# A change to a kernel

A Trainium2 kernel in raw Bass. Each change is traced through the code before it is run; then its result is given, and at the end why.

## The inputs

From the reference program:

~~~python
D_MODEL = 1024
BATCH = 1
SEQ = 512
DEPTH = 1
ATTN_WIDTH = D_MODEL // 2
ATTN_HEAD_DIM = 64
ATTN_QK_DIM = ATTN_HEAD_DIM // 2
ATTN_HEADS = ATTN_WIDTH // ATTN_HEAD_DIM
POOL_WIDTH = D_MODEL // 4
POOL_WINDOWS = (2, 4, 8, 16)
POOL_GROUPS = len(POOL_WINDOWS)
POOL_GROUP_DIM = POOL_WIDTH // POOL_GROUPS
CONV_WIDTH = D_MODEL // 4
CONV_GROUPS = 4
CONV_K = 3
MIX_WIDTH = ATTN_WIDTH + POOL_WIDTH + CONV_WIDTH
IN_WIDTH = 3 * ATTN_WIDTH + POOL_WIDTH + 3 * CONV_WIDTH
D_FF = ((8 * D_MODEL // 3 + 255) // 256) * 256
Q_BLOCK = 128
EPS = 1e-6
N_MEM = 256
BLOCK = 128
FOX_HEADS = 8
FOX_HD = 64
SWA_HEADS = 8
SWA_KV_HEADS = 2
SWA_HD = 64
WINDOW = 128
MEM_HEADS = 4
MEM_HD = 128
N_BRANCH = 3
PEER_HEADS = 8
N_KEYS = 128
N_EXPERTS = N_KEYS * N_KEYS
PEER_QD = 256
PEER_TOPK = 16
PEER_CHUNK = 128
NEG_INF = -1e30
FOX_W = FOX_HEADS * FOX_HD
SWA_W = SWA_HEADS * SWA_HD
SWA_KV_W = SWA_KV_HEADS * SWA_HD
MEM_W = MEM_HEADS * MEM_HD
_drawn_inputs = setup_inputs
def setup_inputs(seed=0):
    out = dict(first_inputs(seed))
    for name, value in second_inputs(seed + 1).items():
        if name != "x":
            out[name + "_2"] = value
    return out
def setup_inputs(seed=0):
    import zlib
    import numpy as np
    out = dict(_drawn_inputs(seed))
    spreads = {}
    factors = {'lambda_q1': 8.0,
     'lambda_k1': 8.0,
     'lambda_q2': 5.238,
     'lambda_k2': 8.0,
     'norm1_g_2': 5.862,
     'b_gate_2': 8.0,
     'fox_q_g_2': 8.0,
     'fox_k_g_2': 8.0,
     'swa_q_g_2': 8.0,
     'swa_k_g_2': 8.0,
     'swa_sinks_2': 37.2,
     'mem_norm_g_2': 8.0,
     'mem_q_g_2': 8.0,
     'mem_k_g_2': 8.0,
     'norm2_g_2': 40.035}
    for name, (base, spread) in spreads.items():
        noise = np.random.default_rng([zlib.crc32(name.encode()), seed]).standard_normal(out[name].shape)
        drawn = base * np.exp(spread * noise) if base else spread * noise
        out[name] = jnp.asarray(drawn.astype(out[name].dtype))
    for name, factor in factors.items():
        out[name] = (out[name] * factor).astype(out[name].dtype)
    return out
~~~

## The kernel

This version passes the check below. Parts that the changes do not touch are left out, as marked.

~~~python
from contextlib import ExitStack
import concourse.bass as bass
from concourse import mybir
P = 128
T = 512
QT = T // P
D = 1024
KD = D // P
DFF = 2816
FT = DFF // P
FFN_GROUPS = (8, 8, 6)
HEADS = 8
# ... lines 13 to 15 left out
KEYS = 128
TOPK = 16
# ... lines 18 to 20 left out
SLAB = 2048
PARTS = 4
PART = SLAB // PARTS
N_ADA = 6 * D // 256
ADA_FIRST = 8
ADA_LATER_AT = 10
N_MID = 93
# ... lines 28 to 37 stand in the diff
I32 = mybir.dt.int32
ALU = mybir.AluOpType
ACT = mybir.ActivationFunctionType
AX = mybir.AxisListType.X
# ... lines 42 to 50 left out
TABLES = [("ident", 128), ("mean_all", 128), ("mean_64", 128), ("mean_128", 128), ("distance", 896),
          ("pool_recip", 1024), ("causal", 128), ("upto", 512), ("swa_distance", 256), ("swa_mask", 256), ("iota", 128),
          ("iota16", 16)]
TABLE_AT = {}
N_TABLE = 0
# ... lines 56 to 62 stand in the diff
        self.count = {}
# ... lines 64 to 72 stand in the diff
        def sem(name):
            return ctx.enter_context(nc.semaphore(name))
        X = sb("X", [P, KD, T])
        A_hi = sb("A_hi", [P, KD, T], F32R)
        A_lo = sb("A_lo", [P, KD, T], F32R)
        with nc.sbuf_tensor("B_plain", [P, KD, T], F32) as B_plain:
            pass
        B_hi = sb("B_hi", [P, KD, T], F32R)
        with nc.sbuf_tensor("B_lo_plain", [P, KD, T], F32) as B_lo_plain:
            pass
        B_lo = sb("B_lo", [P, KD, T], F32R)
        raw = sb("raw", [P, 2, SLAB])
        with nc.sbuf_tensor("W_plain", [P, 4, SLAB], F32) as W_plain:
            pass
# ... lines 87 to 92 stand in the diff
        mod = sb("mod", [P, 48])
        gs = sb("gs", [P, 2, KD])
        small = sb("small", [P, 56])
# ... lines 96 to 102 stand in the diff
                size *= n
            v = arena[:, start:start + size]
            if len(shape) == 2:
                v = v.rearrange("p (a b) -> p a b", b=shape[1])
            if len(shape) == 3:
                v = v.rearrange("p (a b c) -> p a b c", b=shape[1], c=shape[2])
            return v
        ident, mean_all, mean_64, mean_128 = (tab[:, i * P:(i + 1) * P] for i in range(4))
# ... lines 111 to 124 left out
        upto = at(16384, 512)
# ... lines 126 to 139 left out
        rest_a = at(7168, 2, KEYS)
        cand = at(7424, 2, 256)
        cand_rest = at(7936, 256)
        iota16 = at(8192, TOPK)
# ... lines 144 to 167 stand in the diff
        lin_ready = [sem(f"lin_ready{i}") for i in range(4)]
        lin_free = [sem(f"lin_free{i}") for i in range(4)]
        work_ready = [sem(f"work_ready{i}") for i in range(2)]
# ... lines 171 to 191 left out
        hot_ready, hot_used = sem("hot_ready"), sem("hot_used")
        g_copied, g_stored = sem("g_copied"), [sem("g_stored0"), sem("g_stored1")]
        pair_loaded = [sem("pair_loaded0"), sem("pair_loaded1")]
        gelu_stored = [sem("gelu_stored0"), sem("gelu_stored1")]
# ... lines 196 to 201 stand in the diff
            "ffn": (X, T, lambda k: gs[:, 1, k:k + 1], lambda k: mod[:, 24 + k:25 + k], "A"),
            "final": (X, T, lambda k: c_("g_final", k), None, None),
            "second": (X, T, lambda k: c_("g_norm1", k), None, "A"),
            "mem": (mem_t, MEM, lambda k: c_("g_mem", k), None, "B"),
# ... lines 206 to 253 left out
        def _(sp):
            base = N_ADA + N_MID + PAIRS
            sp.dma_start(c_row, cols_in[:, N_COLS:N_COLS + D]).then_inc(c_loaded, 16)
            for s in range(2):
                sp.dma_start(raw[:, s, :], stream[s, :, :]).then_inc(slab_loaded[s], 16)
            sp.dma_start(X[:, :, :], x_in.rearrange("(k p) t -> p k t", p=P)).then_inc(const_loaded, 16)
            for s in range(4):
                sp.dma_start(W_plain[:, s, :], stream[2 + s, :, :]).then_inc(ada_loaded[s], 16)
            def load_slab(n, place):
                sp.dma_start(raw[:, place, :], stream[n, :, :]).then_inc(slab_loaded[place], 16)
            for s in range(6, ADA_FIRST + 2):
                sp.wait_ge(ada_used, s - 5 if s < ADA_FIRST else s - 1)
                load_slab(s, s % 2)
            for s in range(2, ADA_LATER_AT):
                sp.wait_ge(slab_split, s - 1)
                load_slab(ADA_FIRST + s, s % 2)
            for s in range(ADA_FIRST, N_ADA + 2):
                if s < ADA_FIRST + 2:
                    sp.wait_ge(slab_split, ADA_LATER_AT - 1 + s - ADA_FIRST)
                else:
                    sp.wait_ge(ada_used, s - 1)
                load_slab(ADA_LATER_AT + s, s % 2)
            tail = (base - N_ADA) % 2
            with sp.Fori(N_ADA + ADA_LATER_AT + 2, base - tail - 1, 2) as s:
                for j in range(2):
                    sp.wait_ge(slab_split, s + (j - 1 - N_ADA))
                    sp.dma_start(raw[:, j, :], stream[s + j, :, :]).then_inc(slab_loaded[j], 16)
            for s in range(base - tail, base):
                sp.wait_ge(slab_split, s - 1 - N_ADA)
                sp.dma_start(raw[:, s % 2, :], stream[s, :, :]).then_inc(slab_loaded[s % 2], 16)
            def value_slab(s, j):
                slot = (base + j) % 2
                sp.wait_ge(slab_split, s + (j + base - N_ADA - 1))
                sp.dma_start(raw[:, slot, :], stream[s + (base + j), :, :]).then_inc(slab_loaded[slot], 16)
            def pair(s, j):
                if isinstance(s, int):
                    sp.wait_ge(g_stored[j], 8 * GB)
                    sp.wait_ge(g_stored[1 - j], 8 * GB)
# ... lines 292 to 298 stand in the diff
            for j in range(2):
                value_slab(0, j)
            for j in range(2):
                pair(0, j)
            with sp.Fori(2, PAIRS - 1, 2) as s:
# ... lines 304 to 322 stand in the diff
                    pool.wait_ge(slab_used, s + (j - 1))
                def high(part):
                    cols = slice(PART * part, PART * part + PART)
                    pool.tensor_copy(W_hi[:, j, cols], raw[:, j, cols]).then_inc(slab_half, 1)
                def low(part):
                    cols = slice(PART * part, PART * part + PART)
                    pool.wait_ge(slab_half, s * PARTS + (PARTS * j + part + 1))
# ... lines 330 to 336 left out
                low(PARTS - 1).then_inc(slab_split, 1)
            pool.memset(zero[:, :], 0.0).then_inc(zero_ready, 1)
# ... lines 339 to 344 left out
            for s in range(ADA_FIRST, N_ADA):
                pool.wait_ge(slab_loaded[s % 2], 8 * (s - s % 2 + ADA_LATER_AT - 4) + 16)
                w = ada_rows(raw[:, s % 2, :])
                pool.tensor_tensor(w, w, c_rows, ALU.mult).then_inc(ada_times_c, 1)
# ... lines 349 to 359 stand in the diff
            at_ = {"slab": 0, "lin": 0, "work": 0, "turn": 0, "values": 0}
            ready_in = [0, 0, 0, 0]
            mm = pe.matmul
# ... lines 363 to 375 left out
            def slab_done(last):
                tile_signal.append((slab_used, at_["slab"]))
                last.then_inc(slab_used, 1)
# ... lines 379 to 390 left out
            def slab():
                s = at_["slab"]
                at_["slab"] += 1
                pe.wait_ge(slab_split, s + 1)
# ... lines 395 to 402 left out
            def w_tile(slot, a, n=P):
                return W_hi[:, slot, a:a + n], W_lo[:, slot, a:a + n]
            def act_tile(which, k, a=0, n=T):
                hi, lo = (A_hi, A_lo) if which == "A" else (B_hi, B_lo)
                return hi[:, k, a:a + n], lo[:, k, a:a + n]
            def features_on_partitions(which, n_slabs, kts=KD, n=T, beside=iter(())):
                for _ in range(n_slabs):
                    slot = slab()
# ... lines 411 to 416 left out
            def behind_split(which, ks=range(KD), waits=range(KD), n_slabs=1, stride=256):
                slots = [slab() for _ in range(n_slabs)]
                per_slab = stride // P
                banks = [lin() for _ in range(n_slabs * per_slab)]
                for k in ks:
                    if k in waits:
                        take(lo_ready)
                    for i, b in enumerate(banks):
                        lh, ll = w_tile(slots[i // per_slab], stride * k + P * (i % per_slab))
                        rh, rl = act_tile(which, k)
# ... lines 427 to 433 left out
                                tile_signal.append((slab_used, at_["slab"] - n_slabs + 1 + i // per_slab))
                                last.then_inc(slab_used, 1)
            def tokens_on_partitions(which, n_slabs, blocks, first=0, width=256, beside=iter(())):
                for _ in range(n_slabs):
                    if width == 256:
                        slot = slab()
                    else:
                        slot = (N_ADA + at_["slab"] - 1) % 2
# ... lines 442 to 467 left out
            def attention(kind):
# ... lines 469 to 486 left out
                            queries, keys_ = act_tile("B", h // 2, P * q, P), act_tile("A", h // 2)
# ... lines 488 to 504 left out
                def values(u):
# ... lines 506 to 521 left out
                    for i in range(2 * per_head * q, 2 * per_head * (q + 1)):
# ... lines 523 to 527 left out
                        to = bank[gate["bank"]][:, :]
                        (lh, ll), (rh, rl) = w_tile(gate["slot"], 256 * k + P * (m % 2)), act_tile("A", k)
# ... lines 530 to 585 left out
            for br in BRANCHES:
# ... lines 587 to 592 left out
                        lin_done(product(bank[b][:, 0:HEADS], [(act_tile("A", k, P * q, P),
                                                                (wf_hi[:, k, :], wf_lo[:, k, :]))
                                                               for k in range(KD)]), b)
                    stage()
                elif br == "swa":
                    slot = slab()
                    b = lin()
                    lin_done(product(bank[b][:, :], [(w_tile(slot, 256 * k), act_tile("A", k))
                                                     for k in range(KD)]), b)
# ... lines 602 to 616 left out
                slot = slab()
                for m in range(4):
                    b = lin()
                    last = product(bank[b][:, :], [(w_tile(slot, 512 * k + P * m), act_tile("B", k))
                                                   for k in range(4)])
# ... lines 622 to 633 left out
            def u_half(s, odd, j, before=N_MID, token=None):
                slot = (N_ADA + before + odd + (s if isinstance(s, int) else 0)) % 2
# ... lines 636 to 646 stand in the diff
                        token(k)
            def u_slabs(first, n):
                for s in range(first, first + n):
                    for j in range(2):
                        u_half(s, 0, j)
            for h in range(HEADS):
# ... lines 653 to 657 left out
                for q in range(QT):
# ... lines 659 to 664 left out
                    if q in (1, 2):
                        u_half(h, 0, q - 1, before=at_["slab"] - h)
# ... lines 667 to 711 stand in the diff
            outputs_of(PAIRS - 2, 1, final=True)
        @block.scalar
        def _(act):
# ... lines 715 to 717 left out
            def step(ins):
                own[0] += 1
                ins.then_inc(act_step, 1)
                act.wait_ge(act_step, own[0])
            def stage_end():
                act.drain().then_inc(act_stage, 1)
                take(dve_stage)
            def load(to, name):
                a, b = TABLE_AT[name]
                act.dma_start(to, tables_in[:, a:b]).then_inc(table_loaded, 16)
# ... lines 728 to 759 left out
            def norm(name):
                src, n, _, shift, to = NORMS[name]
# ... lines 762 to 792 left out
            def attention(kind):
# ... lines 794 to 800 left out
                for u in range(len(us) + 3):
                    if u < len(us):
                        h, q = us[u]
                        w = P * (a["k1"](q) - a["k0"](q))
                        for p in range(a["parts"]):
# ... lines 806 to 814 left out
                            act.activation(p_place(kind, u, p, turn0)[:, 0:w], L_SLOTS[kind][i % places][:, 0:w],
                                           ACT.Exp, scale=-1.0, bias=small[:, 24 + i % places:25 + i % places],
                                           accum_out=small[:, 28 + i % 4:29 + i % 4]).then_inc(exp_ready, 1)
# ... lines 818 to 987 left out
            act.drain().then_inc(act_stage, 1)
            take(dve_stage)
            act.dma_start(keys.rearrange("p i k -> p (i k)"), keys_in).then_inc(table_loaded, 16)
# ... lines 991 to 994 left out
            act.drain().then_inc(act_stage, 1)
            def gelus(s, odd=0, tokens=None):
                p = (s + odd) % 2 if isinstance(s, int) else odd % 2
                out_ = gelu_out[:, 2 * p:2 * p + 2, :]
                for j in range(2):
                    if tokens:
                        tokens(j)
                    if j == 0:
                        act.wait_ge(a_ready, s + (odd + 1))
                        if not isinstance(s, int) or s >= 2:
                            act.wait_ge(gelu_stored[p], s * 8 + (odd - p) * 8)
# ... lines 1006 to 1015 stand in the diff
                    n = w + QT * (h - 1) - 1
                    act.wait_ge(work_ready[n % 2], n // 2 + 1)
                for half in range(2):
                    copy_to(peer_q[:, h % 2, half, :])
                gelus(h)
            at_["work"] += QT * HEADS
            take(small_ready)
            act.activation(eq[:, 512:1024], eq[:, 0:512], ACT.Exp).then_inc(small_done, 1)
# ... lines 1024 to 1030 stand in the diff
                act.activation(picks_t[:, :, P * q:P * q + P],
                               bank[6 + n % 2][:, 0:3 * P].rearrange("p (i t) -> p i t", i=3), ACT.Copy)\
# ... lines 1033 to 1045 stand in the diff
                            j = per_half * half + 4 * i
                            act.wait_ge(hot_used, t + (GT * q + j + 8))
                            act.activation(stage[:, :, bass.ds(t + j, 4)],
                                           bank[4 + j // 4 % 2][:, :].rearrange("p (t e) -> p e t", t=4), ACT.Copy)\
                                .then_inc(g_copied, 4)
                    for odd in range(2):
                        gelus(s, first + odd, lambda j: tokens(2 * odd + j))
# ... lines 1053 to 1071 stand in the diff
            at_ = {"tile": 0, "work": 0, "turn": 0, "exp": 0, "normed": 0}
            own = [0]
            def step(ins):
                own[0] += 1
                ins.then_inc(dve_step, 1)
                dve.wait_ge(dve_step, own[0])
            def stage_end():
                dve.drain().then_inc(dve_stage, 1)
                take(act_stage)
# ... lines 1081 to 1097 left out
            def rest(k, source, to, first, n=T, followed=True):
                take(hi_ready)
                hi, lo = (A_hi, A_lo) if to == "A" else (B_hi, B_lo)
# ... lines 1101 to 1106 left out
            def norm(name, before=None):
                src, n, gain, shift, to = NORMS[name]
# ... lines 1109 to 1111 left out
                hi, lo = (A_hi, A_lo) if to == "A" else (B_hi, B_lo)
# ... lines 1113 to 1151 left out
            def attention(kind):
# ... lines 1153 to 1156 left out
                def logits(u):
# ... lines 1158 to 1167 left out
                    for p in range(a["parts"]):
# ... lines 1169 to 1175 left out
                        first, times = 3.0e38, -1.0
# ... lines 1177 to 1180 left out
                        elif kind == "swa":
                            bias, first = swa_bias[:, h % 2, 256 - w:256], small[:, 48 + h:49 + h]
# ... lines 1183 to 1187 left out
                def normalise(u):
# ... lines 1189 to 1202 left out
                    if kind == "diff":
                        p1 = p_place(kind, u, 1, n0)
                        step(dve.tensor_scalar(p1, p1, inv[:, 1:2], small[:, 6:7], ALU.mult, ALU.mult))
                        dve.scalar_tensor_tensor(out=S[4 + u % 2], in0=p0, scalar=inv[:, 0:1], in1=p1,
                                                 op0=ALU.mult, op1=ALU.add).then_inc(p_ready, 1)
                    else:
                        dve.tensor_scalar(S[4 + u % 2][:, 0:w], p0[:, 0:w], inv, None, ALU.mult).then_inc(p_ready, 1)
# ... lines 1210 to 1220 left out
            for h in range(HEADS):
                rows = slice(64 * (h % 2), 64 * (h % 2) + 64)
                dve.memset(small[rows, 12 + h // 2:13 + h // 2], -(2.0 ** (h + 1)) * 32 ** -0.5)
            def ada_product(s):
                if 2 <= s < 6:
                    dve.wait_ge(ada_loaded[s - 2], 16)
                else:
                    dve.wait_ge(slab_loaded[s % 2], 16 if s < 2 else 32)
                w = ada_rows(ada_place(s))
                dve.tensor_tensor(w, w, c_rows, ALU.mult).then_inc(ada_times_c, 1)
# ... lines 1231 to 1242 left out
            dve.tensor_scalar(small[:, 48:56], c_("sinks", 0, 8), -1.0, None, ALU.mult)
            dve.tensor_scalar(small[:, 17:18], c_("g_swa_q"), HD ** -0.5, None, ALU.mult)
            dve.tensor_scalar(small[:, 18:19], c_("g_mem_q"), P ** -0.5, None, ALU.mult)
# ... lines 1246 to 1251 stand in the diff
                a = 8 + 24 * i
                return dve.scalar_tensor_tensor(out=gs[:, i, :], in0=mod[:, a:a + 8], scalar=1.0, in1=c_(g, 0, 8),
                                                op0=ALU.add, op1=ALU.mult)
# ... lines 1255 to 1277 left out
            step(dve.drain())
            for i in range(2):
# ... lines 1280 to 1286 left out
                dve.tensor_tensor(y, y, b_gate_t[:, i, :], ALU.mult).then_inc(whole_ready, 1)
# ... lines 1288 to 1290 left out
            for g in range(2):
# ... lines 1292 to 1298 left out
                for r, sums in ((0, a), (1, b)):
                    rows = slice(64 * r, 64 * r + 64)
# ... lines 1301 to 1417 left out
            for h in range(HEADS):
                skip(2)
                for q in range(QT):
                    b, n = work()
                    c = cand[:, q % 2, :]
                    first, second = (top_v[:, q, h, TOPK * i:TOPK * i + TOPK] for i in range(2))
# ... lines 1424 to 1428 left out
                    dve.tensor_tensor(c.rearrange("p (i j) -> p i j", i=TOPK),
                                      first.unsqueeze(2).to_broadcast([P, TOPK, TOPK]),
                                      second_psum.unsqueeze(1).to_broadcast([P, TOPK, TOPK]),
                                      ALU.add).then_inc(work_free[b], 1)
# ... lines 1433 to 1452 left out
            dve.tensor_copy(iota16_psum, iota16)
            dve.tensor_scalar(iwu[:, 0, :], si, 4, None, ALU.logical_shift_right)
            step(dve.tensor_scalar(iwu[:, 1, :], si, 15, None, ALU.bitwise_and))
# ... lines 1456 to 1477 stand in the diff
                                  gelu_in[:, j, :].rearrange("p (i q t) -> p i q t", i=2, q=GB),
# ... lines 1479 to 1496 stand in the diff
    a = w.reshape(k, P, w.shape[1]).transpose(1, 0, 2).reshape(P, -1)
    out = np.zeros((P, SLAB), np.float32)
    out[:, :a.shape[1]] = a
    return out
def _stream(i):
    import numpy as np
    slabs = []
    def columns(w, first=0, last=None):
        for a in range(first, w.shape[1] if last is None else last, 256):
            slabs.append(_slab(w[:, a:a + 256]))
    ada = i["w_ada"][0].T.reshape(N_ADA, 2, P, D).transpose(0, 2, 1, 3).reshape(N_ADA, P, SLAB)
# ... lines 1508 to 1550 left out
def _columns(i):
# ... lines 1552 to 1554 left out
    def rows(a):
# ... lines 1556 to 1570 left out
    return np.ascontiguousarray(np.concatenate([parts[n] for n, _ in COLS] + [rows(i["c"])], 1))
# ... lines 1572 to 1589 left out
    return np.ascontiguousarray(np.concatenate([out[n].astype(np.float32) for n, _ in TABLES], 1))
def kernel(**inputs):
    import numpy as np
    import concourse.bacc as bacc
    from concourse.bass_utils import run_bass_kernel_spmd
    i = {k: np.asarray(v) for k, v in inputs.items()}
    keys_t = np.stack([i["peer_keys1_2"][0], i["peer_keys2_2"][0]], 1).reshape(16, KEYS, P).transpose(2, 0, 1)\
# ... lines 1597 to 1606 stand in the diff
~~~

## The check

Each version is built for the chip and then run in the instruction-level simulator with its race detector on. The run must end, and the outputs must be finite and agree with the reference within bounds. A version can fail by a data race, a semaphore race, a deadlock, NaN or inf, wrong values, a read of memory that it has not written, or a refusal by the build. The simulator fills memory that was never written with NaN and refuses most reads of bytes that still belong to an earlier tile.

## Change 1, to the kernel above

~~~diff
--- before.py
+++ after.py
@@ -28,10 +28,17 @@
 IN_PARTS = N_MID + N_MID % 2
 PAIRS = KEYS // 2
 GT = 64
-GB = T // GT
-U_PICKS, U_TOKENS, U_BETWEEN = 8, 4, 2
-assert HEADS + U_PICKS + GB * (U_TOKENS + U_BETWEEN) == PAIRS and GT % (8 * U_TOKENS) == 0
+TD = T - P
+GB = TD // GT
+U_PICKS = 8
+U_BLOCKS = ((8, 0), (8, 0), (8, 0), (8, 0), (8, 0), (4, 4))
+assert HEADS + U_PICKS + sum(a + b for a, b in U_BLOCKS) == PAIRS and len(U_BLOCKS) == GB and GB % 2 == 0
 U_AT = HEADS + U_PICKS
+HOT_AT = N_MID + U_AT
+SLOTS = 128
+DOTS, DOT_TOKENS = 8, 20
+assert SLOTS // DOTS * DOT_TOKENS == TD - GT
+V_GATHERS = SLOTS // PAIRS
 F32 = mybir.dt.float32
 F32R = mybir.dt.float32r
 U32 = mybir.dt.uint32
@@ -56,7 +63,7 @@
 for _name, _width in TABLES:
     TABLE_AT[_name] = (N_TABLE, N_TABLE + _width)
     N_TABLE += _width
-ARENA = 19170
+ARENA = 18944
 class Taken:
     def __init__(self, eng):
         self.eng = eng
@@ -64,9 +71,9 @@
     def take(self, sem, k=1):
         self.count[sem.name] = self.count.get(sem.name, 0) + k
         self.eng.wait_ge(sem, self.count[sem.name])
-def build(nc, x_in, stream, cols_in, tables_in, mem_in, keys_in, out):
+def build(nc, x_in, stream, cols_in, tables_in, mem_in, keys_in, u_rows, v_rows, out):
     g_dram = nc.dram_tensor("gates_dram", [GB, P, KEYS, GT], F32, kind="Internal").ap()
-    gelu_dram = nc.dram_tensor("gelu_dram", [PAIRS, P, 2 * T], F32, kind="Internal").ap()
+    gelu_dram = nc.dram_tensor("gelu_dram", [PAIRS, P, 2, TD], F32, kind="Internal").ap()
     with ExitStack() as ctx:
         def sb(name, shape, dt=F32):
             return ctx.enter_context(nc.sbuf_tensor(name, shape, dt))
@@ -87,6 +94,7 @@
         W_hi = sb("W_hi", [P, 2, SLAB], F32R)
         W_lo = sb("W_lo", [P, 2, SLAB], F32R)
         tab = sb("tab", [P, 512])
+        ident_r = sb("ident_r", [P, P], F32R)
         col = sb("col", [P, N_COLS])
         wf_hi = sb("wf_hi", [P, KD, HEADS], F32R)
         wf_lo = sb("wf_lo", [P, KD, HEADS], F32R)
@@ -96,7 +104,8 @@
         zero = sb("zero", [P, 1])
         beat = sb("beat", [P, 1])
         arena = sb("arena", [P, ARENA])
-        bank = [ctx.enter_context(nc.psum_tensor(f"bank{i}", [P, 512], F32)) for i in range(8)]
+        two_banks = [ctx.enter_context(nc.psum_tensor(f"banks{2 * i}", [P, 1024], F32)) for i in range(4)]
+        bank = [two_banks[i // 2][:, 512 * (i % 2):512 * (i % 2) + 512] for i in range(8)]
         def at(start, *shape):
             size = 1
             for n in shape:
@@ -144,24 +153,29 @@
         sel = at(3072, 2, QT, P)
         iota_psum = bank[0][:, 0:KEYS]
         iota16_psum = bank[0][:, KEYS:KEYS + TOPK]
-        top_f = [bank[1 + q // 2][:, 256 * (q % 2):256 * (q % 2) + 256].rearrange("p (h s) -> p h s", h=HEADS)
+        top_f = [bank[2 + q // 2][:, 256 * (q % 2):256 * (q % 2) + 256].rearrange("p (h s) -> p h s", h=HEADS)
                  for q in range(QT)]
         eq = at(8720, 2048)
         picks = at(10768, QT, 3, P)
         iw = at(2048, 2, QT * P)
-        picks_t = at(16384, 3, T)
+        picks_t = at(16384, 3, TD)
+        index, dots, gates = at(17536, P), at(17664, P), at(17792, P)
+        h_rows, y_rows = two_banks[1], two_banks[3]
         iota = at(17920, KEYS)
-        hot = at(18048, 4, 2, KEYS)
+        hot = at(17920, 4, 2, KEYS)
         g_stage = at(0, 2, KEYS * GT)
         gate_t = [(B_plain if i < 4 else B_lo_plain)[:, 4 + i % 4, :] for i in range(KD)]
-        gelu_in, g_in, prod = at(0, 2, 2 * T), at(2048, 2, 2 * T), at(4096, 2, 2 * T)
+        gelu_in, g_in, prod = at(0, 2, 2 * TD), at(2048, 2, 2 * TD), at(4096, 2, 2 * TD)
         gelu_out = B_plain[:, 0:4, :]
+        u_got = [B_lo_plain[:, 2 * i:2 * i + 2, :].rearrange("p a b -> p (a b)") for i in range(4)]
+        v_got = [at(8192 + D * i, D) for i in range(4)]
+        y_tok = at(12288, QT, D)
         slab_loaded = [sem("slab_loaded0"), sem("slab_loaded1")]
         ada_loaded = [sem(f"ada_loaded{i}") for i in range(4)]
         ada_used = sem("ada_used")
         ada_times_c = sem("ada_times_c")
         zero_ready = sem("zero_ready")
-        slab_half = sem("slab_half")
+        slab_half, v_half = sem("slab_half"), sem("v_half")
         slab_split = sem("slab_split")
         slab_used = sem("slab_used")
         const_loaded, table_loaded = sem("const_loaded"), sem("table_loaded")
@@ -196,6 +210,13 @@
         a_ready, gelu_ready, act_ready = sem("a_ready"), sem("gelu_ready"), sem("act_ready")
         act_hi_ready, act_lo_ready = sem("act_hi_ready"), sem("act_lo_ready")
         x_done, stored = sem("x_done"), sem("stored")
+        index_ready = sem("index_ready")
+        u_gathered, v_gathered = [sem(f"u_gathered{i}") for i in range(4)], [sem(f"v_gathered{i}") for i in range(4)]
+        u_dotted, v_added = sem("u_dotted"), sem("v_added")
+        rows_ready = sem("rows_ready")
+        dots_gelu = sem("dots_gelu")
+        x_rows_ready = sem("x_rows_ready")
+        block_done = sem("block_done")
         block = ctx.enter_context(nc.Block())
         NORMS = {
             "first": (X, T, lambda k: gs[:, 0, k:k + 1], lambda k: mod[:, k:k + 1], "A"),
@@ -292,7 +313,8 @@
                 else:
                     sp.wait_ge(act_ready, s + (j - 1))
                 sp.wait_ge(gelu_stored[j], s * 8 + 16)
-                sp.dma_start(gelu_in[:, j, :], gelu_dram[s + j, :, :]).then_inc(pair_loaded[j], 16)
+                sp.dma_start(gelu_in[:, j, :], gelu_dram[s + j, :, :, :].rearrange("p i t -> p (i t)"))\
+                    .then_inc(pair_loaded[j], 16)
                 sp.dma_start(g_in[:, j, :].rearrange("p (q x) -> p q x", q=GB),
                              g_dram[:, :, bass.ds(s * 2 + 2 * j, 2), :].rearrange("q p e t -> p q (e t)"))\
                     .then_inc(pair_loaded[j], 16)
@@ -304,19 +326,22 @@
                 for j in range(2):
                     value_slab(s, j)
                     pair(s, j)
-            sp.wait_ge(x_done, 1)
-            sp.dma_start(out.rearrange("(k p) t -> p k t", p=P), X[:, :, :]).then_inc(stored, 16)
-            sp.wait_ge(stored, 16)
+            for n, q in enumerate((QT - 1, *range(QT - 1))):
+                sp.wait_ge(x_done, 2 * n + 2)
+                sp.dma_start(out[P * q:P * q + P, :], y_tok[:, q, :]).then_inc(stored, 16)
+            sp.wait_ge(stored, 16 * QT)
         @block.gpsimd
         def _(pool):
-            def split_whole(s, j, ada=N_ADA - 4):
-                pool.wait_ge(slab_loaded[j], s * 8 + (8 * ada + 16))
-                pool.wait_ge(slab_used, s + (j - 1))
-                pool.tensor_tensor(beat[:, :], zero[:, :], zero[:, :], ALU.add)
+            def low_of(s):
+                pool.tensor_tensor(W_lo[:, s % 2, :], raw[:, s % 2, :], W_hi[:, s % 2, :].bitcast(F32), ALU.subtract)\
+                    .then_inc(slab_split, 1)
+            def split_whole(s):
+                j = s % 2
+                pool.wait_ge(slab_loaded[j], (s - j) * 8 + (8 * (N_ADA - 4) + 16))
+                pool.wait_ge(slab_used, s - 1)
                 pool.tensor_copy(W_hi[:, j, :], raw[:, j, :]).then_inc(slab_half, 1)
-                pool.wait_ge(slab_half, s + (IN_PARTS * (PARTS - 1) + j + 1))
-                pool.tensor_tensor(W_lo[:, j, :], raw[:, j, :], W_hi[:, j, :].bitcast(F32), ALU.subtract)\
-                    .then_inc(slab_split, 1)
+                pool.wait_ge(slab_half, s + (IN_PARTS * (PARTS - 1) + 1))
+                low_of(s)
             def split(s, j, ada=N_ADA - 4):
                 pool.wait_ge(slab_loaded[j], s * 8 + (8 * ada + 16))
                 if not isinstance(s, int) or s >= 2:
@@ -349,11 +374,31 @@
             with pool.Fori(ADA_LATER_AT, IN_PARTS - 1, 2) as s:
                 for j in range(2):
                     split(s, j)
-            with pool.Fori(IN_PARTS, n - n % 2 - 1, 2) as s:
-                for j in range(2):
-                    split_whole(s, j)
-            if n % 2:
-                split_whole(n - 1, 0)
+            def gather(k, got, rows, gathered, used):
+                if k >= 4:
+                    pool.wait_ge(used, k - 3)
+                pool.indirect_dma_start(got[k % 4], None, rows, bass.IndirectOffsetOnAxis(ap=index[:, k:k + 1].bitcast(U32), axis=0))\
+                    .then_inc(gathered[k % 4], 16)
+            n_u = 0
+            for s in range(IN_PARTS, N_MID + PAIRS + 2):
+                split_whole(s)
+                if s >= HOT_AT and n_u < SLOTS:
+                    if s == HOT_AT:
+                        pool.wait_ge(index_ready, 1)
+                    upto = min(SLOTS, (s - HOT_AT) * 8 * DOTS // DOT_TOKENS + 3)
+                    for k in range(n_u, upto):
+                        gather(k, u_got, u_rows, u_gathered, u_dotted)
+                    n_u = upto
+            assert n_u == SLOTS
+            for i in range(2):
+                pool.wait_ge(g_stored[i], 8 * GB)
+            for s in range(N_MID + PAIRS + 2, N_MID + 2 * PAIRS + 2):
+                if s < n:
+                    pool.wait_ge(v_half, s - (N_MID + PAIRS + 1))
+                    low_of(s)
+                k = V_GATHERS * (s - (N_MID + PAIRS + 2))
+                for i in range(V_GATHERS):
+                    gather(k + i, v_got, v_rows, v_gathered, v_added)
         @block.tensor
         def _(pe):
             take = Taken(pe).take
@@ -636,11 +681,12 @@
                 pe.wait_ge(slab_split, s + (odd + before + 1))
                 if not isinstance(s, int) or s + odd > 0:
                     pe.wait_ge(gelu_ready, s * 2 + (2 * odd + j - 1))
+                to = bank[6 + j][:, 0:TD]
                 for k in range(KD):
-                    (lh, ll), (rh, rl) = w_tile(slot, D * j + P * k), act_tile("A", k)
-                    mm(bank[6 + j][:, :], lh, rh, start=k == 0, stop=False)
-                    mm(bank[6 + j][:, :], lh, rl, start=False, stop=False)
-                    last = mm(bank[6 + j][:, :], ll, rh, start=False, stop=k == KD - 1)
+                    (lh, ll), (rh, rl) = w_tile(slot, D * j + P * k), act_tile("A", k, 0, TD)
+                    mm(to, lh, rh, start=k == 0, stop=False)
+                    mm(to, lh, rl, start=False, stop=False)
+                    last = mm(to, ll, rh, start=False, stop=k == KD - 1)
                     if k == KD - 1:
                         last.then_inc(slab_used if j else a_ready, 1)
                     if token:
@@ -667,45 +713,70 @@
                 at_["slab"] += 1
             u_slabs(HEADS, U_PICKS)
             stage()
-            for q in range(QT):
+            for k in range(KD):
+                hi, lo = act_tile("A", k, TD, P)
+                to = h_rows[:, P * k:P * k + P]
+                mm(to, hi, ident_r[:, :], start=True, stop=False, skip_group_check=True)
+                last = mm(to, lo, ident_r[:, :], start=False, stop=True, skip_group_check=True)
+            last.then_inc(rows_ready, 1)
+            for q in range(QT - 1):
                 b = turn()
                 for i in range(3):
                     last = pe.transpose(bank[6 + b][:, P * i:P * i + P], picks[:, q, i, :], ident)
                 last.then_inc(turn_ready[b], 1)
             stage()
             pe.drain().then_inc(hot_used, 4)
-            for q in range(GB):
-                per_half = GT // (2 * U_TOKENS)
-                first = U_AT + (U_TOKENS + U_BETWEEN) * q
-                with pe.Fori(0, U_TOKENS - 1, 2) as s:
+            first = U_AT
+            for q, (with_tokens, between) in enumerate(U_BLOCKS):
+                per_half = GT // (2 * with_tokens)
+                every = KD // per_half
+                with pe.Fori(0, with_tokens - 1, 2) as s:
                     t = s * (2 * per_half)
                     for half in range(4):
                         def token(k):
-                            j = per_half * half + k
+                            if k % every:
+                                return
+                            j = per_half * half + k // every
                             if j % 4 == 0:
                                 pe.wait_ge(g_copied, t + (GT * q + j + 4))
                             pe.wait_ge(hot_ready, t + (GT * q + j + 1))
                             mm(bank[4 + j // 4 % 2][:, P * (j % 4):P * (j % 4) + P], hot[:, j % 4, 0, :],
                                hot[:, j % 4, 1, :], start=True, stop=True).then_inc(hot_used, 1)
                         u_half(s, first + half // 2, half % 2, token=token)
-                u_slabs(first + U_TOKENS, U_BETWEEN)
-            def outputs_of(s, odd, first=False, final=False):
+                u_slabs(first + with_tokens, between)
+                first += with_tokens + between
+            pe.wait_ge(g_copied, TD + 8)
+            pe.wait_ge(gelu_ready, KEYS)
+            pe.wait_ge(u_dotted, SLOTS)
+            for q in (QT - 1, *range(QT - 1)):
+                for m in range(KD):
+                    last = mm(two_banks[q][:, P * m:P * m + P], X[:, m, P * q:P * q + P], ident, start=True, stop=False,
+                              skip_group_check=True)
+                last.then_inc(x_rows_ready, 1)
+            def outputs_of(s, odd, final=False):
                 slot = (N_ADA + N_MID + PAIRS + odd) % 2
                 pe.wait_ge(slab_split, s + (odd + N_MID + PAIRS + 1))
                 pe.wait_ge(act_lo_ready, s + (odd + 1))
-                for j in range(2):
-                    for m in range(KD):
-                        lh, ll = w_tile(slot, D * j + P * m)
-                        rh, rl = act_tile("B", 4 + 2 * odd + j)
-                        mm(bank[m][:, :], lh, rh, start=first and j == 0, stop=False, skip_group_check=True)
-                        mm(bank[m][:, :], lh, rl, start=False, stop=False, skip_group_check=True)
-                        last = mm(bank[m][:, :], ll, rh, start=False, stop=final and j == 1, skip_group_check=True)
-                last.then_inc(slab_used, 1)
-            pe.wait_ge(g_copied, T + 8)
-            pe.wait_ge(gelu_ready, KEYS)
-            outputs_of(0, 0, first=True)
-            outputs_of(0, 1)
-            with pe.Fori(2, PAIRS - 3, 2) as s:
+                def part(q, half, j):
+                    to = two_banks[q][:, 512 * half:512 * half + 512]
+                    lh, ll = act_tile("B", 4 + 2 * odd + j, P * q, P)
+                    rh, rl = w_tile(slot, D * j + 512 * half, 512)
+                    mm(to, lh, rh, start=False, stop=False, skip_group_check=True)
+                    mm(to, ll, rh, start=False, stop=False, skip_group_check=True)
+                    return mm(to, lh, rl, start=False, stop=final and j == 1, skip_group_check=True)
+                if final:
+                    for q in range(QT - 1):
+                        for half in range(2):
+                            for j in range(2):
+                                last = part(q, half, j)
+                        last.then_inc(block_done, 1)
+                else:
+                    for j in range(2):
+                        for q in range(QT - 1):
+                            for half in range(2):
+                                last = part(q, half, j)
+                    last.then_inc(slab_used, 1)
+            with pe.Fori(0, PAIRS - 3, 2) as s:
                 for odd in range(2):
                     outputs_of(s, odd)
             outputs_of(PAIRS - 2, 0)
@@ -1006,10 +1077,9 @@
                     else:
                         n = 2 * s + 2 + N_MID - HEADS if isinstance(s, int) and s < HEADS else s + (odd + 1 + N_MID)
                         act.wait_ge(slab_used, n)
-                    act.activation(out_[:, j, :], bank[6 + j][:, :], ACT.Gelu).then_inc(gelu_ready, 1)
+                    act.activation(out_[:, j, 0:TD], bank[6 + j][:, 0:TD], ACT.Gelu).then_inc(gelu_ready, 1)
                 act.wait_ge(gelu_ready, s * 2 + (2 * odd + 2))
-                act.dma_start(gelu_dram[s + odd, :, :], out_.rearrange("p j t -> p (j t)"))\
-                    .then_inc(gelu_stored[p], 16)
+                act.dma_start(gelu_dram[s + odd, :, :, :], out_[:, :, 0:TD]).then_inc(gelu_stored[p], 16)
             w = at_["work"]
             for h in range(HEADS):
                 if h >= 2:
@@ -1024,7 +1094,7 @@
             for s in range(HEADS, HEADS + U_PICKS):
                 gelus(s)
             stage_end()
-            for q in range(QT):
+            for q in range(QT - 1):
                 n = at_["turn"]
                 at_["turn"] += 1
                 act.wait_ge(turn_ready[n % 2], n // 2 + 1)
@@ -1033,13 +1103,13 @@
                     .then_inc(turn_free[n % 2], 1)
             stage_end()
             act.drain().then_inc(g_copied, 8)
-            for q in range(GB):
+            first = U_AT
+            for q, (with_tokens, between) in enumerate(U_BLOCKS):
                 if q >= 2:
                     act.wait_ge(g_stored[q % 2], 16 * (q // 2))
                 stage = g_stage[:, q % 2, :].rearrange("p (e t) -> p e t", t=GT)
-                per_half = GT // (2 * U_TOKENS)
-                first = U_AT + (U_TOKENS + U_BETWEEN) * q
-                with act.Fori(0, U_TOKENS - 1, 2) as s:
+                per_half = GT // (2 * with_tokens)
+                with act.Fori(0, with_tokens - 1, 2) as s:
                     t = s * (2 * per_half)
                     def tokens(half):
                         for i in range(per_half // 4):
@@ -1053,19 +1123,35 @@
                 act.wait_ge(g_copied, 8 + GT * (q + 1))
                 act.dma_start(g_dram[q].rearrange("p e t -> p (e t)"), g_stage[:, q % 2, :])\
                     .then_inc(g_stored[q % 2], 16)
-                for s in range(first + U_TOKENS, first + U_TOKENS + U_BETWEEN):
+                for s in range(first + with_tokens, first + with_tokens + between):
                     gelus(s)
+                first += with_tokens + between
+            act.wait_ge(u_dotted, SLOTS)
+            act.activation(dots, dots, ACT.Gelu).then_inc(dots_gelu, 1)
+            def high(s, j):
+                slab = s + (j + N_MID + PAIRS)
+                slot = (N_MID + PAIRS + j) % 2
+                act.wait_ge(slab_loaded[slot], s * 8 + (8 * (N_MID + PAIRS + j - slot + N_ADA - 4) + 16))
+                act.wait_ge(slab_used, slab - 1)
+                act.activation(W_hi[:, slot, :], raw[:, slot, :], ACT.Copy).then_inc(v_half, 1)
             def operand(s, j):
                 act.wait_ge(act_ready, s + (j + 1))
                 if not isinstance(s, int):
                     act.wait_ge(slab_used, s + (j + N_MID + PAIRS - 1))
-                act.activation(B_hi[:, 4 + 2 * j:6 + 2 * j, :], prod[:, j, :].rearrange("p (i t) -> p i t", i=2),
+                act.activation(B_hi[:, 4 + 2 * j:6 + 2 * j, 0:TD], prod[:, j, :].rearrange("p (i t) -> p i t", i=2),
                                ACT.Copy).then_inc(act_hi_ready, 1)
             for j in range(2):
                 operand(0, j)
             with act.Fori(2, PAIRS - 1, 2) as s:
                 for j in range(2):
+                    high(s, j)
                     operand(s, j)
+            act.wait_ge(v_added, SLOTS)
+            act.activation(y_tok[:, QT - 1, 0:512], bank[6][:, :], ACT.Copy).then_inc(x_done, 1)
+            for q in range(QT - 1):
+                act.wait_ge(block_done, q + 1)
+                act.wait_ge(x_done, 2 * q + 2)
+                act.activation(y_tok[:, q, 0:512], bank[2 * q][:, :], ACT.Copy).then_inc(x_done, 1)
         @block.vector
         def _(dve):
             take = Taken(dve).take
@@ -1246,6 +1332,7 @@
             take(small_done, 2)
             step(dve.tensor_tensor(small[:, 7:8], small[:, 5:6], small[:, 4:5], ALU.subtract))
             dve.tensor_scalar(small[:, 6:7], small[:, 7:8], -LAMBDA_INIT, None, ALU.add)
+            dve.tensor_copy(ident_r[:, :], ident)
             dve.tensor_tensor(wf_lo[:, :, :], c_("w_forget", 0, 64).rearrange("p (k h) -> p k h", k=KD),
                               wf_hi[:, :, :].bitcast(F32), ALU.subtract)
             def gain(i, g):
@@ -1456,22 +1543,41 @@
             for q in range(QT):
                 dve.tensor_copy(top_f[q], top_iu[:, q, :, :])
             step(dve.tensor_copy(sel.rearrange("p i q s -> p (i q s)"), iwu.rearrange("p i s -> p (i s)")))
-            for q in range(QT):
+            for q in (QT - 1, *range(QT - 1)):
                 for i in range(2):
                     step(dve.tensor_tensor(eq3, sel[:, i, q, :].unsqueeze(2).to_broadcast([P, P, TOPK]),
                                            iota16_psum.unsqueeze(1).to_broadcast([P, P, TOPK]), ALU.is_equal))
                     step(dve.tensor_tensor(eq4, eq4, top_f[q][:, :, TOPK * i:TOPK * i + TOPK].unsqueeze(2)
                                            .to_broadcast([P, HEADS, TOPK, TOPK]), ALU.mult))
                     step(dve.tensor_reduce(picks[:, q, i, :], eq3, AX, ALU.add))
-            stage_end()
-            stage_end()
-            with dve.Fori(0, T - 3, 4) as t:
+                if q == QT - 1:
+                    step(dve.scalar_tensor_tensor(out=dots, in0=picks[:, q, 0, :], scalar=float(KEYS), in1=picks[:, q, 1, :],
+                                                  op0=ALU.mult, op1=ALU.add))
+                    dve.tensor_copy(index.bitcast(U32), dots).then_inc(index_ready, 1)
+                    dve.tensor_copy(gates, picks[:, q, 2, :])
+            stage_end()
+            stage_end()
+            def one_hot(t, j):
+                dve.wait_ge(hot_used, t + (j + 1))
+                dve.tensor_scalar(hot[:, j % 4, 0, :], iota_psum, picks_t[:, 0, bass.ds(t + j, 1)], None, ALU.is_equal)
+                dve.tensor_scalar(hot[:, j % 4, 1, :], iota_psum, picks_t[:, 1, bass.ds(t + j, 1)],
+                                  picks_t[:, 2, bass.ds(t + j, 1)], ALU.is_equal, ALU.mult)\
+                    .then_inc(hot_ready, 1)
+            def dot(k, c):
+                dve.wait_ge(u_gathered[c % 4], k * 4 + (16 * (c // 4) + 16))
+                dve.scalar_tensor_tensor(out=u_got[c % 4], in0=u_got[c % 4], scalar=1.0, in1=h_rows[:, :], op0=ALU.mult,
+                                         op1=ALU.mult, accum_out=dots[:, bass.ds(k + c, 1)]).then_inc(u_dotted, 1)
+            dve.wait_ge(rows_ready, 1)
+            with dve.Fori(0, SLOTS // DOTS, 1) as n:
+                c = 0
+                for j in range(DOT_TOKENS):
+                    one_hot(n * DOT_TOKENS, j)
+                    if (j + 1) * DOTS // DOT_TOKENS > c:
+                        dot(n * DOTS, c)
+                        c += 1
+            with dve.Fori(TD - GT, TD - 3, 4) as t:
                 for j in range(4):
-                    dve.wait_ge(hot_used, t + (j + 1))
-                    dve.tensor_scalar(hot[:, j, 0, :], iota_psum, picks_t[:, 0, bass.ds(t + j, 1)], None, ALU.is_equal)
-                    dve.tensor_scalar(hot[:, j, 1, :], iota_psum, picks_t[:, 1, bass.ds(t + j, 1)],
-                                      picks_t[:, 2, bass.ds(t + j, 1)], ALU.is_equal, ALU.mult)\
-                        .then_inc(hot_ready, 1)
+                    one_hot(t, j)
             def gated(s, j):
                 dve.wait_ge(pair_loaded[j], s * 16 + 32)
                 dve.tensor_tensor(prod[:, j, :].rearrange("p (i q t) -> p i q t", i=2, q=GB),
@@ -1479,18 +1585,35 @@
                                   g_in[:, j, :].rearrange("p (q i t) -> p i q t", i=2, q=GB), ALU.mult)\
                     .then_inc(act_ready, 1)
                 dve.wait_ge(act_hi_ready, s + (j + 1))
-                dve.tensor_tensor(B_lo[:, 4 + 2 * j:6 + 2 * j, :], prod[:, j, :].rearrange("p (i t) -> p i t", i=2),
-                                  B_hi[:, 4 + 2 * j:6 + 2 * j, :].bitcast(F32), ALU.subtract)\
+                dve.tensor_tensor(B_lo[:, 4 + 2 * j:6 + 2 * j, 0:TD], prod[:, j, :].rearrange("p (i t) -> p i t", i=2),
+                                  B_hi[:, 4 + 2 * j:6 + 2 * j, 0:TD].bitcast(F32), ALU.subtract)\
                     .then_inc(act_lo_ready, 1)
+            def add_rows(s, j):
+                for i in range(V_GATHERS):
+                    k = s * V_GATHERS + (V_GATHERS * j + i)
+                    c = V_GATHERS * j + i
+                    dve.wait_ge(v_gathered[c], s * (8 * V_GATHERS // 2) + 16)
+                    dve.wait_ge(v_added, k)
+                    dve.scalar_tensor_tensor(out=y_rows[:, :], in0=v_got[c], scalar=dots[:, bass.ds(k, 1)], in1=y_rows[:, :],
+                                             op0=ALU.mult, op1=ALU.add).then_inc(v_added, 1)
+            dve.wait_ge(dots_gelu, 1)
+            step(dve.tensor_tensor(dots, dots, gates, ALU.mult))
             for j in range(2):
                 gated(0, j)
+            dve.wait_ge(x_rows_ready, 1)
+            for j in range(2):
+                add_rows(0, j)
             with dve.Fori(2, PAIRS - 1, 2) as s:
                 for j in range(2):
                     gated(s, j)
-            dve.wait_ge(slab_used, N_MID + 2 * PAIRS)
-            for m in range(KD):
-                dve.tensor_tensor(X[:, m, :], bank[m][:, :], X[:, m, :], ALU.add)
-            dve.drain().then_inc(x_done, 1)
+                    add_rows(s, j)
+            dve.wait_ge(v_added, SLOTS)
+            dve.wait_ge(x_done, 1)
+            dve.tensor_copy(y_tok[:, QT - 1, 512:1024], bank[7][:, :]).then_inc(x_done, 1)
+            for q in range(QT - 1):
+                dve.wait_ge(block_done, q + 1)
+                dve.wait_ge(x_done, 2 * q + 3)
+                dve.tensor_copy(y_tok[:, q, 512:1024], bank[2 * q + 1][:, :]).then_inc(x_done, 1)
 def _slab(w):
     import numpy as np
     k = w.shape[0] // P
@@ -1597,10 +1720,11 @@
         .reshape(P, 16 * KEYS)
     arrays = {"x_t": np.ascontiguousarray(i["x"][0].T), "weights": _stream(i), "columns": _columns(i),
               "tables": _tables(), "mem_t_in": np.ascontiguousarray(i["mem_2"][0].T),
-              "keys_t": np.ascontiguousarray(keys_t)}
+              "keys_t": np.ascontiguousarray(keys_t), "u_rows": np.ascontiguousarray(i["peer_u_2"][0]),
+              "v_rows": np.ascontiguousarray(i["peer_v_2"][0])}
     nc = bacc.Bacc("TRN2", target_bir_lowering=False, num_devices=1)
     args = [nc.dram_tensor(n, a.shape, F32, kind="ExternalInput").ap() for n, a in arrays.items()]
-    out = nc.dram_tensor("out_t", (D, T), F32, kind="ExternalOutput").ap()
+    out = nc.dram_tensor("out", (T, D), F32, kind="ExternalOutput").ap()
     build(nc, *args, out)
     r = run_bass_kernel_spmd(nc, [arrays], core_ids=[0])
-    return np.ascontiguousarray(r.results[0]["out_t"].T)[None]
+    return np.asarray(r.results[0]["out"])[None]
~~~

### Trace

1. The diff in order, with no judgement.
 - Constants: TD=384, GB=6, U_BLOCKS, HOT_AT=109, SLOTS=128, DOTS=8, DOT_TOKENS=20, V_GATHERS=2.
 - ARENA goes from 19170 to 18944 words; `ident_r` is added (512 B). `u_rows`/`v_rows` are inputs; `gelu_dram` is reshaped.
 - PSUM becomes four two-bank tensors. `top_f` moves to banks 2 and 3; `h_rows` is banks 2-3, `y_rows` banks 6-7.
 - Arena views `index`, `dots`, `gates`, `hot`, `v_got`, `y_tok` are added or moved; `u_got` lies in B_lo_plain.
 - New semaphores: v_half, index_ready, u_gathered, v_gathered, u_dotted, v_added, rows_ready, dots_gelu, x_rows_ready, block_done.
 - SP stores four token blocks. Pool splits statically, gathers rows, and leaves the high half of late slabs to ACT.
 - PE: TD columns, `h_rows`, token spacing, X rows into PSUM, outputs with tokens on partitions.
 - ACT: TD, three pick blocks, `high`, final copies. DVE: dots, `add_rows`, final copies. Host: new arrays, output (T, D).

2. Constants and space. 8+8+(5·8+8)=64=PAIRS, and 128/8·20=320=384-64, so the asserts hold. `hot` is 17920+1024=18944, exactly the arena. The arena shrinks by 904 B and `ident_r` adds 512 B, so SBUF does not grow. Some `at(...)` lines are left out, so their ends cannot be checked. `picks_t` ends at 16384+1152=17536, where `index` begins; `gates` ends at 17920.

3. Pool's static split. At s=94, the threshold `s + (IN_PARTS * (PARTS - 1) + 1)` is 94+282+1=377, one past 94·4=376 parts. `slab_loaded` uses (s-j)·8, equal to the old even-s form. `slab_used >= s-1` also matches. The removed `beat` operation feeds no printed reader.

4. Do the U gathers hang against the tokens? With d=s-109, Pool has gathered floor(3.2d)+3 rows after slab 109+d. Before token 8d+7, DVE needs floor(0.4·(8d+7))=floor(3.2d+2.8) dots, never more.
 - In the other direction, the largest k is floor(3.2d)+2 and waits `u_dotted >= k - 3`, floor(3.2d)-1 dots, near token 8d-2.5. The one-hot lead of four puts the needed matmul below token 8d, in slabs before s.
 - At d=1, k=5 waits for two dots, made after five tokens, all in slab 109. At d=40, the last gather k=127 waits for 124 dots, 310 tokens, already in slab 147. No cycle.

5. Token counts. With 8 token slabs, per_half=4, every=2, and `t = s * 8`: s=0 covers tokens 0..15 and s=6 covers 48..63. ACT copies one group of four per half; `hot_used` at 4+tokens meets `t + GT*q + j + 8`. Block 6 has per_half=8 and covers 16 tokens a slab. g_stored reaches 3·16=48=8·GB on each. These close.

6. Buffers of the dots. `u_got` is DMA-written after `u_dotted` frees each slot, and `dots` is copied to `index` before `accum_out` writes it. `dots_gelu` follows `u_dotted >= 128`, so B_lo is free before `gated` writes it. `v_got` overlaps `g_stage`; Pool's `pool.wait_ge(g_stored[i], 8 * GB)` covers it. The dot reads one PSUM operand and one SBUF operand, which is legal for VectorE.

7. Start of the V phase: each queue is written out in order.
 - Pool: s=159 waits `v_half >= 159-158 = 1`, runs low_of(159), then gathers k=0,1. s=160 waits `v_half >= 2`, runs low_of(160), then gathers k=2,3.
 - ACT: operand(0,0), operand(0,1); then in the loop at s=2 high(2,0), operand(2,0), high(2,1), operand(2,1).
 - DVE: gated(0,0), gated(0,1), add_rows(0,0) for k=0,1, add_rows(0,1) for k=2,3; then gated(2,0), add_rows(2,0), and so on.

8. Can these queues all advance? The first trip:
 - Slabs 157 and 158 were split whole by Pool. PE finishes outputs_of(0,0), so `slab_used` reaches 158.
 - high(2,0) waits `slab_used >= 158` and gives v_half=1. Pool runs low_of(159) and gathers rows 0 and 1. DVE finishes add_rows(0,0).
 - ACT next is operand(2,0): `act.wait_ge(act_ready, s + (j + 1))` is act_ready >= 3. Only `gated` increments it, and gated(0,0) and gated(0,1) gave 2.
 - The third increment is gated(2,0), which DVE issues after add_rows(0,1).
 - add_rows(0,1) waits `v_gathered[2] >= 16`, the gather of k=2.
 - Pool issues k=2 only after `pool.wait_ge(v_half, 2)`.
 - The second v_half increment is high(2,1), which ACT issues after operand(2,0).

9. Is there a gap in that ring? Pool's `if s < n:` guard would skip the wait only if n were at most 160. The definition of n is left out, but the removed loop had to split all value slabs, so n is at least 93+128=221, which ends beyond 160. No other line increments `v_half`, `act_ready` or `v_gathered[2]`. The SP loads and PE's outputs_of(0,1) need none of the three to be ahead, and supply none of them. The waits stand in fixed program order on each engine, so no schedule avoids it. The ring is ACT (act_ready 3) → DVE (v_gathered[2]) → Pool (v_half 2) → ACT.

10. X in PSUM, taken briefly. `last = mm(two_banks[q][:, P * m:P * m + P], X[:, m, ...], ident, start=True, stop=False` issues four starts per bank. The Trainium skill (PSUM page) says that a first matmul clears the written bits of the whole 2 KiB bank on its quadrants, data kept. After m=3, columns 0..383 have clear bits, and the first `start=False` write of `part` over 512 columns overwrites X there. Residual values would be lost for q=0..2. `y_rows` is added to by VectorE, which ignores the bits. These outputs come after the stall in step 8.

11. The final copies. `x_done` runs 1, 2, 3...: ACT and DVE alternate through 2q+2 and 2q+3, and SP waits 2n+2, so the counts match. The host reshaping to (T, D) agrees with `out[P * q:P * q + P, :]`.

12. Weighing. Two faults stand: the wait ring among ACT, DVE and Pool at the second value-slab trip, and the cleared bits over X. The ring is certain on every schedule and stops the run before any output is stored, so the wrong values are never compared. The forecast is a deadlock.

Verdict before the run: it deadlocks (chance of passing: 2 in 100).

### Result

The version deadlocked.

~~~text
DeadlockException: Deadlock detected!
simulate(): machine quiescent with 41 timeline(s) still parked — deadlock:
  core 0 I-11260: parked on SemWait { wait: SyncWait { sync_type: semaphore, id: 166, ant_name: Some("act_lo_ready"), wait_mode: sem_ge_reg, wait_value: None, wait_reg: Some("PE_tmp_11257") }, receive_overhead_ns: 29 }
~~~

## Trying a fix

Step 8 found this ring. I-11260 is likely PE in `outputs_of(2, 0)`, awaiting the third `act_lo_ready`, which `gated(2, 0)` never gives. Issuing each step's gathers before its `v_half` wait breaks the ring. Step 10's cleared bits over X are mended too.

~~~diff
--- before.py
+++ after.py
@@ -394,10 +394,10 @@
                 pool.wait_ge(g_stored[i], 8 * GB)
             for s in range(N_MID + PAIRS + 2, N_MID + 2 * PAIRS + 2):
+                k = V_GATHERS * (s - (N_MID + PAIRS + 2))
+                for i in range(V_GATHERS):
+                    gather(k + i, v_got, v_rows, v_gathered, v_added)
                 if s < n:
                     pool.wait_ge(v_half, s - (N_MID + PAIRS + 1))
                     low_of(s)
-                k = V_GATHERS * (s - (N_MID + PAIRS + 2))
-                for i in range(V_GATHERS):
-                    gather(k + i, v_got, v_rows, v_gathered, v_added)
         @block.tensor
         def _(pe):
@@ -751,5 +751,5 @@
             for q in (QT - 1, *range(QT - 1)):
                 for m in range(KD):
-                    last = mm(two_banks[q][:, P * m:P * m + P], X[:, m, P * q:P * q + P], ident, start=True, stop=False,
+                    last = mm(two_banks[q][:, P * m:P * m + P], X[:, m, P * q:P * q + P], ident, start=m % 4 == 0, stop=False,
                               skip_group_check=True)
                 last.then_inc(x_rows_ready, 1)
~~~

Pair m's rows now follow only `high` of pair m+1, which needs `gated` of pair m, already ahead of `add_rows`. Gather k still waits for `v_added` k-3, so no buffer is reused early. One start per bank leaves every X column's bit set, so `part` adds. Left-out arena views, open PSUM groups read by VectorE and faults hidden past the stall are the risks; passing is likelier than not. Chance of passing: 72 in 100.

The patched version passed the check.

The run confirms that both hunks together pass; the patched version was not run on a chip, and neither hunk is proven alone. The patch cures the ring. It adds no effective order, since `high` already follows the `gated` behind those `v_added` rows, and gives up nothing. The forecast's "Pair m's rows now follow only `high` of pair m+1" fails for m=0, whose gathers wait for no `v_half`; "Gather k still waits" holds from k=4.

## Why change 1 failed

The deciding rule is read off the code: an engine's queue advances in program order, so no increment may stand behind a wait that needs it, through however many queues. Before the change Pool's splits of the value slabs waited for no `v_half`, and DVE waited for no gather of Pool's, so this ring did not exist.

A chip would hang too: the Trainium skill (Debugging Trainium Hangs) lists an unsatisfiable set of semaphore waits as a cause of hangs.

The trace in hindsight. The forecast of a deadlock was right. Steps 7 and 8 decided it by writing out the Pool, ACT and DVE queues, and they hold. Step 9 leaned on the left-out definition of `n`, bounded it from the value slabs, and the result agrees.

Step 10's second fault stands in the failing code, though no run showed it alone. The overwrite itself falls in `outputs_of(0,0)`, which step 8 has PE finish before the stall, so step 10's last sentence holds only for the copies and stores of the outputs. No output was stored, so the lost values were never compared. The patched version does not have it: `start=m % 4 == 0` clears each bank once. The arena ends left out in step 2 did not show up as a fault.

To carry over. When an engine's loop gains a wait on another engine's progress ahead of work that a third engine needs, write out the first two trips of every queue and check that no increment stands behind its own consumer.
